# A change to a kernel

A Trainium2 kernel in raw Bass. Each change is traced through the code before it is run; then its result is given, and at the end why.

## The inputs

From the reference program:

~~~python
D_MODEL = 1024
BATCH = 1
SEQ = 256
DEPTH = 2
N_MEM = 256
RMS_EPS = 1e-6
N_SUBNORMS = 6
ML_HEADS = 4
ML_QK_DIM = D_MODEL // 2 // ML_HEADS
ML_V_DIM = D_MODEL // ML_HEADS
ML_CHUNK = 64
ML_GATE_CAP = 15.0
ML_IN_WIDTH = 2 * ML_HEADS * ML_QK_DIM + 2 * D_MODEL + 2 * ML_HEADS
SB_HEADS = 16
SB_HEAD_DIM = D_MODEL // SB_HEADS
SB_BLOCK = 128
XA_HEADS = 4
XA_HEAD_DIM = D_MODEL // XA_HEADS
D_FF = -(-8 * D_MODEL // (3 * 256)) * 256
N_ML_LAYERS = (DEPTH + 1) // 2
N_SB_LAYERS = DEPTH // 2
DEPTH_2 = 1
CHUNK = 64
Q_BLOCK = 128
EPS = 1e-6
HG_HEADS = 4
HG_DK = 128
HG_DV = 128
HG_WIDTH = HG_HEADS * HG_DK
FOX_HEADS = 8
FOX_DH = 64
FOX_WIDTH = FOX_HEADS * FOX_DH
MEM_HEADS = 4
MEM_DH = 128
MEM_WIDTH = MEM_HEADS * MEM_DH
N_BRANCH = 3
D_FF_2 = 2816
CONV_W = 3
IN_SPLITS = (HG_WIDTH, HG_WIDTH, HG_WIDTH, HG_WIDTH,
             FOX_WIDTH, FOX_WIDTH, FOX_WIDTH, FOX_HEADS,
             MEM_WIDTH, N_BRANCH * D_MODEL)
_drawn_inputs = setup_inputs
def setup_inputs(seed=0):
    out = dict(first_inputs(seed))
    for name, value in second_inputs(seed + 1).items():
        if name != "x":
            out[name + "_2"] = value
    return out
def setup_inputs(seed=0):
    import zlib
    import numpy as np
    out = dict(_drawn_inputs(seed))
    spreads = {}
    factors = {'ml_head_gain': 2.983,
     'mem_2': 2.677,
     'norm_mix_g_2': 8.0,
     'norm_mem_g_2': 8.0,
     'hgrn_lb_logits_2': 8.0,
     'hgrn_norm_g_2': 8.0,
     'fox_f_bias_2': 8.0,
     'fox_q_norm_g_2': 8.0,
     'fox_k_norm_g_2': 8.0,
     'mem_q_norm_g_2': 8.0,
     'mem_k_norm_g_2': 8.0,
     'norm_ffn_g_2': 8.0,
     'ffn_conv_b_2': 27.442}
    for name, (base, spread) in spreads.items():
        noise = np.random.default_rng([zlib.crc32(name.encode()), seed]).standard_normal(out[name].shape)
        drawn = base * np.exp(spread * noise) if base else spread * noise
        out[name] = __import__('jax').numpy.asarray(drawn.astype(out[name].dtype))
    for name, factor in factors.items():
        out[name] = (out[name] * factor).astype(out[name].dtype)
    return out
~~~

## The kernel

This version passes the check below. Parts that the changes do not touch are left out, as marked.

~~~python
from contextlib import ExitStack
import concourse.bass as bass
from concourse import mybir
ALU = mybir.AluOpType
ACT = mybir.ActivationFunctionType
AX = mybir.AxisListType
F32 = mybir.dt.float32
BF16 = mybir.dt.bfloat16
F32R = mybir.dt.float32r
U8 = mybir.dt.uint8
EPS = 1e-6
BIG = -1.0e30
D = 1024
NT = 2
FF = 2816
FT = FF // 128
NJ = FT // 2
# ... lines 18 to 31 stand in the diff
        1), ("am0", 1)),
        "ml_act": (("mlq1", 1), ("ml_ig", 1), ("ml_fg", 1), ("ml_lf", 1), ("mlk1", 1), ("ml_em", 1), ("lb_exp", 1)),
        "ml_dve": (("mlq0", 1), ("ml_b15", 1), ("ml_a", 1), ("ml_d", 1), ("ml_ng", 1), ("mlk0", 1), ("ml_acol", 1),
        ("lb_e", 1)),
        "m2_act": (("mk_act", 1), ("mv_act", 1), ("h_ln", 1), ("hi_act", 1), ("fq_act", 1), ("fk_act", 1), ("f_ln",
        1), ("h_A01", 1), ("fv_act", 1), ("mq_act", 1)),
        "m2_dve": (("mk_dve", 1), ("mv_dve", 1), ("h_k", 1), ("h_G", 1), ("hi_dve", 1), ("fq_dve", 1), ("fk_dve", 1),
        ("f_u", 1), ("f_min", 1), ("f_c", 1), ("f_ng", 1), ("fv_dve", 1), ("f_gq", 1), ("f_cc", 1), ("mq_dve", 1)),
        "heads_T": (("ya_T", 4), ("fqT_T", 4), ("fkT_T", 4), ("mkT_T", 4), ("mqT_T", 4)),
        "heads_a": (("fqT_a", 2), ("fkT_a", 2), ("mkT_a", 2), ("mqT_a", 2)),
        "heads_d": (("fqT_d", 2), ("fkT_d", 2), ("mkT_d", 2), ("mqT_d", 2)),
        "heads_n": (("fq_n", 2), ("fk_n", 2), ("mq_n", 2), ("mk_n", 2)),
}
class Piece:
    def __init__(self, n, of, raw, hi, lo):
        self.n, self.of, self.raw, self.hi, self.lo = n, of, raw, hi, lo
class Chunk:
    def __init__(self, n, src, view, pieces, tm_no, cut):
        self.n, self.src, self.view, self.pieces, self.tm_no, self.cut = n, src, view, pieces, tm_no, cut
        self.end = pieces[-1].n + 1
class Rows:
    def __init__(self, h, l, sem, need):
        self.h, self.l, self.sem, self.need, self.met = h, l, sem, need, 0
# ... lines 55 to 59 left out
def build_program(nc, I, out):
    ctx = ExitStack()
    with ctx:
        def sb(name, shape, dt=F32):
            return ctx.enter_context(nc.sbuf_tensor(name, shape, dt))
        ps = ctx.enter_context(nc.psum_tensor("ps", [128, 8, 512], F32))
# ... lines 66 to 70 left out
        RR = sb("RR", [128, 11264], F32R)
# ... lines 72 to 88 left out
        ar = sb("ar", [128, 13056])
        def reg(off, n):
            return ar[:, off:off + n]
        def rr(off, k):
            return RR[:, off:off + 256 * k].rearrange("p (k t) -> p k t", t=256)
        taken = [0]
        def stat(n):
            o = taken[0]
            taken[0] += n
            return st[:, o:o + n]
# ... lines 99 to 104 stand in the diff
        mem_n = [reg(5648, 2048).rearrange("p (t d) -> p t d", t=2), reg(6144, 2048).rearrange("p (t d) -> p t d", t=2)]
        def heads(x, n):
            return x.rearrange("p (h d) -> p h d", h=n)
        def two(x):
            return x.rearrange("p (a c) -> p a c", a=2)
        x2 = I["x"].rearrange("o (t p) d -> p (o t) d", p=128)
        m1 = I["mem"].rearrange("o (t p) d -> p (o t) d", p=128)
        m2 = I["mem_2"].rearrange("o (t p) d -> p (o t) d", p=128)
        o2 = out.rearrange("o (t p) d -> p (o t) d", p=128)
        def gain1(l, i):
# ... lines 115 to 119 left out
        C = {}
        order = []
        pieces = []
# ... lines 123 to 216 left out
        def end(name):
            return C[name].end
        S = {}
        for name in NAMES.split():
            S[name] = ctx.enter_context(nc.semaphore(name))
        before = {}
# ... lines 223 to 239 left out
        q3 = reg(0, 1024).rearrange("p (h t) -> p h t", h=4)
        k3 = reg(1024, 1024).rearrange("p (h t) -> p h t", h=4)
        V4 = reg(2048, 2064).rearrange("p (t h d) -> p t h d", t=2, h=4)
        DP = reg(4112, 1536).rearrange("p (h c) -> p h c", h=4)
        og = reg(5648, 2048).rearrange("p (t d) -> p t d", t=2)
        sq = reg(9488, 512)
        rows = reg(7696, 1792).rearrange("p (n t) -> p n t", t=256)
        ig, fg, spc, av, mv_, dv, ng = (rows[0:4, i, :] for i in range(7))
        xq = [reg(512 * i, 512).rearrange("p (k t) -> p k t", k=2) for i in range(3)]
        P_of = [[reg(b + 512 * i, 512).rearrange("p (t m) -> p t m", t=2) for i in range(3)] for b in (1536, 1536, 5120)]
# ... lines 250 to 255 stand in the diff
        Sp = [reg(6144 + 768 * i, 768).rearrange("p (h c) -> p h c", h=2) for i in range(3)]
        Aw = [reg(8448 + 768 * i, 768).rearrange("p (h c) -> p h c", h=2) for i in range(2)]
        Oh2 = [r[:, 0:2, :] for r in Hr] + [XTh[:, 6:8, :]]
        Ol2 = [r[:, 2:4, :] for r in Hr] + [XTl[:, 6:8, :]]
        mk = Vx[:, 0, :].rearrange("p (t d) -> p t d", t=2)
        mv = Vx[:, 1, :].rearrange("p (t d) -> p t d", t=2)
        hq, hf, hk, hG = (reg(1024 * i, 1024).rearrange("p (h t) -> p h t", h=4) for i in range(4))
        KQ = [reg(4096, 1024), reg(1024, 1024)]
        Am = reg(5120, 1024).rearrange("p (g t) -> p g t", g=8)
        A01 = reg(6144, 512).rearrange("p (h t) -> p h t", h=4)
        hi = reg(6656, 1024).rearrange("p (t d) -> p t d", t=2)
        hg = reg(7680, 1024).rearrange("p (t d) -> p t d", t=2)
        fq, fk, fv, mq = (reg(8704 + 1024 * i, 1024).rearrange("p (t d) -> p t d", t=2) for i in range(4))
        fl, fc = reg(12800, 256)[0:8, :], fcr[:, :]
# ... lines 270 to 272 left out
        sqa = [Kx[:, 4 * i:4 * i + 4, :].rearrange("p k t -> p (k t)") for i in range(2)] + [reg(7680, 1024), reg(5120, 1024)]
        hn_src = [(fq, 8), (fk, 8), (mq, 4), (mk, 4)]
        yah, yal, ybh, ybl, ych, ycl = (rr(4096 + 1024 * i, 4) for i in range(6))
        mkT = reg(3072, 1024).rearrange("p (k t) -> p k t", k=4)
# ... lines 277 to 279 left out
        PTf = reg(1536, 1536).rearrange("p (h c) -> p h c", h=4)
        mg = reg(8704, 2048).rearrange("p (t d) -> p t d", t=2)
        bt = reg(10752, 1024)
# ... lines 283 to 290 left out
        def tensor_program(pe):
            def fm(name, X, bank):
                for i, p in enumerate(C[name].pieces):
                    o = ps[:, bank, 256 * i:256 * i + 256]
                    pe.wait_ge(S["w_lo"], p.n + 1)
                    for k in range(8):
                        if X.met <= k:
                            pe.wait_ge(X.sem, X.need[k])
                            X.met = k + 1
                        pe.matmul(o, p.hi[:, k, :], X.h[:, k, :], start=k == 0, stop=False)
# ... lines 301 to 306 stand in the diff
                    r = slice(128 * t, 128 * t + 128)
                    if t and second:
                        pe.wait_ge(*at(*second))
                    for i, p in enumerate(C[name].pieces):
                        if not t:
                            pe.wait_ge(S["w_lo"], p.n + 1)
                        for k in range(2):
                            g = k0 + 2 * i + k
                            if X.met <= g:
                                pe.wait_ge(X.sem, X.need[g])
                                X.met = g + 1
                            pe.matmul(o, X.h[:, g, r], p.hi[:, k, :], start=g == 0, stop=False)
                            pe.matmul(o, X.h[:, g, r], p.lo[:, k, :], start=False, stop=False)
                            m = pe.matmul(o, X.l[:, g, r], p.hi[:, k, :], start=False, stop=g == K - 1)
                        if t:
                            m.then_inc(S["w_used"], 1)
                    if not t:
                        m.then_inc(S["tm_first"], 1)
            def gate_rows(name, X, bank, m, n):
                p, = C[name].pieces
                pe.wait_ge(S["w_lo"], p.n + 1)
# ... lines 328 to 333 left out
                t.then_inc(S["w_used"], 1)
            def turn(src, nk, sem, need, banks, done, own=False):
                for t in range(NT):
                    pe.wait_ge(*at(sem, need[t]))
# ... lines 338 to 354 left out
            def scores(l, h, q, k, nk):
# ... lines 356 to 360 left out
                m.then_inc(S["xs"], 1)
            def weights(l, h):
                pe.wait_ge(S["xp"], 4 * l + h + 1)
                if h:
                    pe.wait_ge(S["xt"], 4 * l + h)
# ... lines 366 to 369 left out
                s.then_inc(S["xw"], 1)
            def outputs(l, h, v, nk):
                pe.wait_ge(S["xt"], 4 * l + h + 1)
                if h:
                    pe.wait_ge(S["xo"], 4 * l + h)
# ... lines 375 to 379 left out
                s.then_inc(S["xv"], 1)
            def cross_attention(l, X, between):
                O = Rows(XTh, XTl, S["xo"], [4 * l + k // 2 + 1 for k in range(8)])
                for i in range(7):
                    if i < 4:
                        if i == 0:
                            pe.wait_ge(X.sem, X.need[2])
                        fm(f"xq{l}_{i}", X, i)
                    if 1 <= i < 5:
                        h = i - 1
                        if h < 2:
                            pe.wait_ge(S["K_act"], 2 * l + 2)
                            pe.wait_ge(S["K_dve"], 2 * l + 2)
                        else:
                            pe.wait_ge(S["xe"], 4 * l + h - 1)
                        pe.wait_ge(S["xq"], 4 * l + h + 1)
                        scores(l, h, xq[h % 3], Kx[:, 2 * h:2 * h + 2, :], 2)
                    if 2 <= i < 6:
                        if i == 2:
                            pe.wait_ge(S["V_dve"], 2 * l + 2)
                            if l:
                                pe.wait_ge(S["m_lo"], 16)
                        weights(l, i - 2)
                    if i >= 3:
                        if i == 3:
                            pe.wait_ge(S["V_act"], 2 * l + 2)
                        outputs(l, i - 3, Vx, 2)
                    if i in between:
                        between[i]()
                    if i in (4, 5):
                        out_chunk(f"xo{l}_", i - 4, O)
# ... lines 411 to 417 stand in the diff
                    pe.wait_ge(S["f_lo"], e)
                    h = Hr[j % 3]
                    pp = C[f"d{f}_{j}"].pieces
                    for i, t in ([(0, 0), (1, 0), (0, 1), (1, 1)] if last else [(0, 0), (0, 1), (1, 0), (1, 1)]):
                        p = pp[i]
                        if not t:
                            pe.wait_ge(S["w_lo"], p.n + 1)
                        r = slice(128 * t, 128 * t + 128)
                        for half in range(2):
                            o, c = ps[:, 2 * t + half, :], slice(512 * half, 512 * half + 512)
                            pe.matmul(o, h[:, i, r], p.hi[:, 0, c], start=j == 0 and i == 0, stop=False)
                            pe.matmul(o, h[:, i, r], p.lo[:, 0, c], start=False, stop=False)
                            m = pe.matmul(o, h[:, 2 + i, r], p.hi[:, 0, c], start=False, stop=last and i == 1)
                        if t:
                            m.then_inc(S["w_used"], 1)
# ... lines 433 to 444 stand in the diff
                down(NJ - 1)
            pe.wait_ge(S["g1_in"], 16)
            pe.wait_ge(*at("ident", 1))
            pe.transpose(ps[:, 6, 0:96], grows[0:96, 0, :], ident[0:96, 0:96]).then_inc(S["gains_T"], 1)
            X = norm_rows(0)
            pe.wait_ge(S["n_lo"], 3)
            fm("mlq0", X, 0)
            fm("mlq1", X, 1)
            gate_rows("mlg", X, 2, 4, 2)
            fm("mlk0", X, 3)
            pe.wait_ge(*at("mlq0", 1))
            fm("mlk1", X, 0)
# ... lines 457 to 464 left out
            m.then_inc(S["ml_cols"], 1)
# ... lines 466 to 468 left out
            for h in (1, 2, 3, 0):
# ... lines 470 to 476 left out
                pe.matmul(ps[:, b, 256:384], sel, ng[:, 128:256], start=False, stop=True,
                          skip_group_check=True).then_inc(S["ml_log"], 1)
            pe.wait_ge(S["ml_dec"], 4)
            pe.wait_ge(S["g2_in"], 13 * 16)
            pe.transpose(ps[:, 6, 0:53], grows[0:53, 1, :], ident[0:53, 0:53]).then_inc(S["gains_T"], 1)
            pe.wait_ge(S["gains"], 2)
# ... lines 483 to 486 left out
            pe.wait_ge(S["m_lo"], 4)
            for h in range(4):
                b = 4 + h
                pe.matmul(ps[:, b, 0:256], k3[:, h, 0:128], q3[:, h, :], start=True, stop=True)
                pe.matmul(ps[:, b, 256:384], k3[:, h, 128:256], q3[:, h, 128:256], start=True, stop=True).then_inc(S["ml_qk"], 1)
            pe.wait_ge(S["ml_p"], 4)
            mem_rows(0, 1)
            pe.wait_ge(S["mlv_act"], 1)
            tm("mlo0a", X, 0, 8, (1, 2), ("mlv_dve", 1))
            tm("mlo0b", X, 4, 8, (1, 2))
            pe.wait_ge(S["mlv_act"], 2)
# ... lines 498 to 500 left out
            pe.wait_ge(S["m_lo"], 8)
            pe.wait_ge(*at("v_ones", 1))
            for h in range(4):
                pe.matmul(ps[:, 4 + h, 0:257], DP[:, h, 0:128], V4[:, 0, h, 0:257], start=True, stop=True).then_inc(S["ml_num"], 1)
            pe.wait_ge(S["ml_og"], 4)
            keys(0, 0, 0, M)
            pe.wait_ge(S["ml_hs"], 1)
            for h in range(4):
                pe.matmul(ps[:, 4 + h, 0:257], DP[:, h, 128:256], V4[:, 0, h, 0:257], start=True, stop=False)
                pe.matmul(ps[:, 4 + h, 0:257], DP[:, h, 256:384], V4[:, 1, h, 0:257], start=False, stop=True).then_inc(S["ml_num"], 1)
            keys(0, 1, 1, M)
            pe.wait_ge(S["K_dve"], 1)
            keys(0, 2, 0, M)
            pe.wait_ge(S["ml_hs"], 2)
            values(0, 0, "a", M)
            pe.wait_ge(S["K_dve"], 2)
            pe.wait_ge(S["K_act"], 1)
            turn(xn, 8, "ml_z", (1, 2), (0, 1, 2, 3), "z_T")
            values(0, 0, "b", M)
            O = Rows(XTh, XTl, S["z_lo"], [k + 1 for k in range(8)])
            pe.wait_ge(S["z_lo"], 3)
            out_chunk("mlw", 0, O, ("z_lo", 7))
            out_chunk("mlw", 1, O, ("z_lo", 8))
            out_chunk("mlw", 2, O)
            out_chunk("mlw", 3, O)
            keys(0, 3, 5, M)
            pe.wait_ge(S["V_dve"], 1)
            pe.wait_ge(S["V_act"], 1)
            values(0, 1, "a", M)
            X = norm_rows(1)
            values(0, 1, "b", M)
            cross_attention(0, X, {})
            pe.wait_ge(S["xe"], 4)
            keys(1, 0, 4, M)
# ... lines 535 to 541 stand in the diff
            values(1, 0, "b", M)
            X = norm_rows(3)
            sb_O = Rows(Tiles([Hr[i // 2][:, i % 2, :] for i in range(6)] + [XTh[:, 6, :], XTh[:, 7, :]]),
                        Tiles([Hr[i // 2][:, 2 + i % 2, :] for i in range(6)] + [XTl[:, 6, :], XTl[:, 7, :]]),
                        S["sb_lo"], [k // 2 + 1 for k in range(8)])
            def sb_scores(p):
                for h in range(2):
                    o = ps[:, 4 + 2 * (p % 2) + h, :]
                    r = slice(64 * h, 64 * h + 64)
                    pe.matmul(o[:, 0:128], identb[:, :], mStr[:, :], start=True, stop=False, skip_group_check=True)
# ... lines 552 to 555 left out
                m.then_inc(S["sb_z"], 1)
            def sb_weights(p):
                pe.wait_ge(S["sb_sp"], p + 1)
# ... lines 559 to 564 left out
                m.then_inc(S["sb_w"], 1)
            def sb_values(p):
                c = 256 * (p % 2)
                pe.wait_ge(S["sb_a"], p + 1)
# ... lines 569 to 575 left out
                m.then_inc(S["sb_v"], 1)
            for i in range(10):
                if i == 0:
                    pe.wait_ge(X.sem, X.need[2])
# ... lines 580 to 582 left out
                    pe.wait_ge(S["V_dve"], 3)
                    pe.wait_ge(S["V_act"], 3)
# ... lines 585 to 589 left out
                if i == 2:
                    pe.wait_ge(S["sb_k"], 2)
                    fm("sbq2", X, 0)
                if i == 3:
                    pe.wait_ge(S["sbv_dve"], 1)
                    fm("sbk2", X, 1)
                    pe.wait_ge(S["sbv_act"], 1)
                    fm("sbq3", X, 2)
                if i == 4:
                    pe.wait_ge(S["sb_q"], 3)
                    tm("sbv1a", X, 0, 8, (0, 1), ("sb_k", 3))
                    tm("sbv1b", X, 4, 8, (0, 1))
                if i == 5:
                    pe.wait_ge(S["sb_q"], 4)
                    fm("sbk3", X, 2)
                if i == 6:
                    pe.wait_ge(S["sbv_act"], 2)
                    keys(1, 3, 1, M)
                if i == 7:
                    pe.wait_ge(S["sbv_dve"], 2)
                    out_chunk("sbo", 0, sb_O, ("sb_k", 4))
                if i < 8:
                    if i >= 2:
                        pe.wait_ge(S["sb_a"], i - 1)
                    if i % 2 == 0:
                        pe.wait_ge(S["sb_q"], i // 2 + 1)
                        pe.wait_ge(S["sb_k"], i // 2 + 1)
# ... lines 617 to 619 left out
                if i >= 2:
                    p = i - 2
                    if p % 4 == 0:
                        pe.wait_ge(S["sbv_dve"], p // 4 + 1)
                        pe.wait_ge(S["sbv_act"], p // 4 + 1)
                    if p >= 2 and p % 2 == 0:
                        pe.wait_ge(S["sb_lo"], p // 2)
                    sb_values(p)
            pe.wait_ge(S["K_act"], 4)
# ... lines 629 to 631 left out
            pe.wait_ge(S["g3_in"], 32)
            pe.transpose(ps[:, 4, 0:88], grows[0:88, 2, :], ident[0:88, 0:88]).then_inc(S["gains_T"], 1)
# ... lines 634 to 636 left out
            def mem2_half(part):
                if part == 0:
                    pe.wait_ge(S["V_dve"], 4)
                    pe.wait_ge(S["V_act"], 4)
                    pe.wait_ge(S["gains"], 3)
                else:
                    pe.wait_ge(S["m_lo"], 12)
# ... lines 644 to 655 left out
            pe.wait_ge(X.sem, X.need[2])
# ... lines 657 to 660 left out
            def level(j, i):
                n = 128 if i == 7 else 64
                b0 = 4 + 2 * (j % 2)
                if i == 7:
                    pe.wait_ge(*at("h_k", 1))
                    pe.wait_ge(S["h_q"], 2)
                    pair = [(k8[:, g, :], q8[:, g, :]) for g in range(8)]
                else:
                    pe.wait_ge(S["h_m1"], i + 1)
                    pe.wait_ge(S["h_m2"], i + 1)
# ... lines 671 to 673 left out
                    else:
                        pe.wait_ge(S["h_cp"], j - 1)
# ... lines 676 to 680 left out
                m.then_inc(S["h_A"], 1)
            pe.wait_ge(S["h_q"], 1)
# ... lines 683 to 795 left out
            for i in range(7):
                if i == 1:
                    pe.wait_ge(S["gate"], 3)
                    tm("gate3a", X, 0, 8, (0, 1), ("gate", 4))
                    tm("gate3b", X, 4, 8, (0, 1))
                if i == 2:
                    pe.wait_ge(S["gate"], 5)
                    tm("gate4a", X, 0, 8, (2, 3), ("gate", 6))
                    tm("gate4b", X, 4, 8, (2, 3))
                if i == 3:
                    pe.wait_ge(S["gate"], 7)
                    tm("gate5a", X, 0, 8, (0, 1), ("gate", 8))
                    tm("gate5b", X, 4, 8, (0, 1))
                if i == 4:
                    pe.wait_ge(S["gate"], 9)
                    tm("br00a", Ya, 0, 4, (2, 3), ("gate", 10))
                if i == 5:
                    pe.wait_ge(S["gate"], 11)
                    tm("br01a", Ya, 0, 4, (0, 1), ("gate", 12))
                if i == 6:
                    pe.wait_ge(S["mg0"], 1)
                    tm("br10a", Yb, 0, 4, (2, 3), ("mg0", 2))
                if 1 <= i < 5:
# ... lines 819 to 824 left out
                    if h >= 2:
                        pe.wait_ge(S["xe"], 8 + h - 1)
# ... lines 827 to 831 left out
            pe.wait_ge(S["mg0"], 4)
            tm("br20a", Yc, 0, 4, (1, 3), ("mt", 2))
            pe.wait_ge(S["mg0"], 3)
            tm("br11a", Yb, 0, 4, (0, 2), ("mt", 1))
            turn(mg[:, :, 0:512], 4, "mg", (3, 4), (4, 5, 6, 7), "mT_T", own=True)
            pe.wait_ge(S["mt"], 3)
            tm("br21a", Yc, 0, 4, (1, 3), ("mt", 4))
            Xm = Rows(XTh, XTl, S["mT_lo"], [k + 1 for k in range(8)])
            pe.wait_ge(S["mt"], 5)
            out_chunk("mo", 0, Xm, ("mt", 6))
            turn(mg[:, :, 512:1024], 4, "mg", (7, 8), (4, 5, 6, 7), "mT_T", own=True)
            pe.wait_ge(S["mt"], 7)
# ... lines 844 to 848 left out
        def scalar_program(act):
            made = [0]
            own = [0]
            def hi_to(n):
                while made[0] < min(n, len(pieces)):
# ... lines 854 to 856 left out
                    if p.n >= NSP:
                        act.wait_ge(S["w_used"], p.n - NSP + 1)
                    act.activation(p.hi, p.raw, ACT.Copy).then_inc(S["w_hi"], 1)
                    made[0] += 1
            def past(name):
                hi_to(end(name) + NSP)
            def step(i):
                own[0] += 1
                i.then_inc(S["act_step"], 1)
                return own[0]
            def squares(no):
                for t in range(NT):
                    if no == 0:
                        act.wait_ge(S[f"x_in{t}"], 16)
                    else:
                        act.wait_ge(S["resid"], 2 * no - 1 + t)
                    act.activation(xn[:, t, :], xr[:, t, :], ACT.Square, accum_out=n_st[no][t][0]).then_inc(S["n_sq"], 1)
            def mem_squares(i):
                for t in range(NT):
                    act.wait_ge(S[f"mem{i}_in{t}"], 16)
                    act.activation(mem_n[i][:, t, :], mem_tm[:, t, :], ACT.Square, accum_out=m_st[i][t][0]).then_inc(S["m_sq"], 1)
            def norm_hi(no, g):
                for k in range(8):
                    b, half = half_bank(k, (0, 1, 2, 3))
                    act.wait_ge(S["n_T"], 8 * no + k + (1 if half else 3))
                    if half:
                        act.wait_ge(S["n_lo"], 8 * no + k - 1)
                    act.activation(XTh[:, k, :], ps[:, b, 256 * half:256 * half + 256], ACT.Copy,
                                   scale=g[:, k:k + 1]).then_inc(S["n_hi"], 1)
            def mem_hi(i, part, g):
                for k in range(4):
                    b, half = half_bank(k, (6, 7))
                    act.wait_ge(S["m_T"], 8 * i + 4 * part + k + (1 if half else 3))
                    if half:
                        act.wait_ge(S["m_lo"], 8 * i + 4 * part + k - 1)
                    act.activation(memTh[:, 4 * part + k, :], ps[:, b, 256 * half:256 * half + 256], ACT.Copy,
                                   scale=g[:, 4 * part + k:4 * part + k + 1]).then_inc(S["m_hi"], 1)
            def post_squares(i, first, second):
                for t in range(NT):
                    sem, v = (first, second)[t]
                    act.wait_ge(*at(sem, v))
                    act.activation(heads(xn[:, t, :], 2), ps[:, 2 * t:2 * t + 2, :], ACT.Square,
                                   accum_out=pa_st[i][t][0]).then_inc(S["pa_sq"], 1)
            def evac(dst, name, bank, sem, t=1):
                act.wait_ge(*((S["w_used"], end(name)) if t else (S["tm_first"], C[name].tm_no)))
                act.activation(dst, ps[:, bank, :], ACT.Copy).then_inc(S[sem], 1)
            def through(dst, f, name, banks, sem):
                for t in range(NT):
                    act.wait_ge(*((S["w_used"], end(name)) if t else (S["tm_first"], C[name].tm_no)))
                    act.activation(dst(t), ps[:, banks[t], :], f).then_inc(S[sem], 1)
            def exps(l, h, scale):
                act.wait_ge(S["xm"], 4 * l + h + 1)
# ... lines 909 to 912 left out
                e.then_inc(S["xe"], 1)
            def weights(l, h):
                act.wait_ge(S["xw"], 4 * l + h + 1)
                act.activation(PT_of[l][h % 2], two(ps[:, 6, :]), ACT.Copy).then_inc(S["xt"], 1)
            def outputs(l, h, nk, dst):
                act.wait_ge(S["xv"], 4 * l + h + 1)
                act.activation(dst[:, h * nk:h * nk + nk, :].rearrange("p a t -> p (a t)"), ps[:, 7, 0:256 * nk],
                               ACT.Copy).then_inc(S["xo_hi"], 1)
            def cross_attention(l, between):
                for i in range(7):
                    if i < 4:
                        past(f"xq{l}_{i}")
                    if 1 <= i < 5:
                        exps(l, i - 1, 256.0 ** -0.5)
                    if 2 <= i < 6:
                        weights(l, i - 2)
                    if i >= 3:
                        outputs(l, i - 3, 2, XTh)
                    if i in between:
                        between[i]()
                    if i in (4, 5):
                        past(f"xo{l}_{i - 4}")
                past(f"xo{l}_2")
# ... lines 936 to 959 stand in the diff
                    act.activation(Hr[j % 3][:, 0:2, :].rearrange("p a t -> p (a t)"), f_prod[j % 2],
                                   ACT.Copy).then_inc(S["f_hi"], 1)
                    if j >= 2:
                        past(f"d{f}_{j - 2}")
                past(f"d{f}_{NJ - 2}")
            act.dma_start(grows[0:96, 0, :], I["norm_gains"].rearrange("l i (k p) -> (l i k) p", p=128)).then_inc(S["g1_in"], 16)
            act.dma_start(gb[0:4, 0:1], I["ml_b_gate"][:, 0:4].rearrange("o p -> p o")).then_inc(S["gb_in"], 16)
            act.dma_start(gb[0:4, 1:2], I["ml_b_gate"][:, 4:8].rearrange("o p -> p o")).then_inc(S["gb_in"], 16)
            act.wait_ge(*at("mhalf", 1))
            step(act.activation(junk, mhalf[:, :], ACT.Square))
            squares(0)
            hi_to(2)
            act.wait_ge(S["gains"], 1)
# ... lines 973 to 976 left out
            act.wait_ge(S["w_used"], end("mlq1"))
            act.activation(q3[:, 2:4, :], two(ps[:, 1, :]), ACT.Copy).then_inc(S["mlq1"], 1)
            past("mlg")
            act.wait_ge(S["w_used"], end("mlg"))
# ... lines 981 to 984 left out
            act.wait_ge(S["act_step"], step(act.activation(fg, fg, ACT.Exp, scale=-15.0)))
# ... lines 986 to 988 left out
            act.wait_ge(S["w_used"], end("mlk1"))
            act.activation(k3[:, 2:4, :], two(ps[:, 0, :]), ACT.Copy).then_inc(S["mlk1"], 1)
# ... lines 991 to 994 left out
            for n, h in enumerate((1, 2, 3, 0)):
                act.wait_ge(S["ml_log"], n + 1)
                act.activation(DP[:, h, 0:256], ps[:, 4 + h, 0:256], ACT.Exp, bias=acol[:, h:h + 1])
                act.activation(DP[:, h, 256:384], ps[:, 4 + h, 256:384], ACT.Exp, bias=acol[:, 8 + h:9 + h]).then_inc(S["ml_dec"], 1)
            act.wait_ge(S["tm_first"], C["mlv0b"].tm_no)
            act.activation(V4[:, 0, 0:2, 0:256], two(ps[:, 1, :]), ACT.Copy).then_inc(S["mlv_act"], 1)
            act.wait_ge(S["gains"], 2)
            mem_hi(0, 0, gain2(0))
            past("mlv1b")
            act.wait_ge(S["tm_first"], C["mlv1b"].tm_no)
            act.activation(V4[:, 0, 2:4, 0:256], two(ps[:, 3, :]), ACT.Copy).then_inc(S["mlv_act"], 1)
# ... lines 1006 to 1009 left out
            act.wait_ge(S["m_x"], 2)
# ... lines 1011 to 1013 left out
            for t in range(NT):
                act.wait_ge(S["ml_hs"], t + 1)
                for h in range(4):
                    if t or h:
                        act.wait_ge(S["h_sq"], 4 * t + h)
                    act.activation(sq[:, 0:256], heads(xn[:, t, :], 4)[:, h, :], ACT.Square,
                                   accum_out=h_st[t][0][:, h:h + 1]).then_inc(S["h_sq"], 1)
# ... lines 1021 to 1023 left out
            act.wait_ge(S["w_used"], end("K0_1"))
            act.activation(Kx[:, 2:4, :], two(ps[:, 1, :]), ACT.Copy).then_inc(S["K_act"], 1)
# ... lines 1026 to 1028 left out
            for k in range(8):
                b, half = half_bank(k, (0, 1, 2, 3))
                act.wait_ge(S["z_T"], k + (1 if half else 3))
                if half:
                    act.wait_ge(S["z_lo"], k - 1)
                act.activation(XTh[:, k, :], ps[:, b, 256 * half:256 * half + 256], ACT.Copy,
                               scale=g[:, k:k + 1]).then_inc(S["z_hi"], 1)
# ... lines 1036 to 1042 left out
            act.wait_ge(S["w_used"], end("K0_3"))
            act.activation(Kx[:, 6:8, :], two(ps[:, 5, :]), ACT.Copy).then_inc(S["K_act"], 1)
# ... lines 1045 to 1054 left out
            act.wait_ge(S["w_used"], end("K1_1"))
            act.activation(Kx[:, 2:4, :], two(ps[:, 5, :]), ACT.Copy).then_inc(S["K_act"], 1)
# ... lines 1057 to 1066 left out
            def sb_q(c):
                past(f"sbq{c}")
                act.wait_ge(S["w_used"], end(f"sbq{c}"))
                act.activation(qT[:, 2 * c:2 * c + 2, :], two(ps[:, (0, 2, 0, 2)[c], :]), ACT.Copy,
                               scale=0.125).then_inc(S["sb_q"], 1)
            for i in range(10):
# ... lines 1073 to 1090 left out
                if i == 6:
                    past("K1_3")
                    act.wait_ge(S["w_used"], end("K1_3"))
                    act.activation(Kx[:, 6:8, :], two(ps[:, 1, :]), ACT.Copy).then_inc(S["K_act"], 1)
                if i == 7:
                    past("sbo0")
                if i < 8:
                    b, s = 4 + 2 * (i % 2), Sp[i % 3]
                    act.wait_ge(S["sb_z"], i + 1)
# ... lines 1100 to 1227 left out
            def gate(i, banks):
                through(lambda t: sig(i, t), ACT.Sigmoid, f"gate{i}b", banks, "gate")
            def fox_outputs(g):
                act.wait_ge(S["fx_v"], g + 1)
                act.activation(ybh[:, 2 * g:2 * g + 2, :], two(ps[:, 4, :]), ACT.Copy).then_inc(S["yb_hi"], 1)
# ... lines 1233 to 1275 left out
            act.wait_ge(S["gains"], 3)
            feed_forward(2)
        def vector_program(dve):
            made = [0]
            own = [0]
            def lo_to(n):
                while made[0] < min(n, len(pieces)):
                    p = pieces[made[0]]
                    dve.wait_ge(S["w_hi"], p.n + 1)
                    dve.tensor_tensor(p.lo, p.raw, p.hi.bitcast(F32), ALU.subtract).then_inc(S["w_lo"], 1)
                    made[0] += 1
            def past(name):
                lo_to(end(name) + NSP)
            def step(i):
                own[0] += 1
                i.then_inc(S["dve_step"], 1)
                return own[0]
            def gain_columns(i):
                n, o, b = ((96, 0, 6), (53, 96, 6), (88, 149, 4))[i]
                dve.wait_ge(S["gains_T"], i + 1)
                dve.tensor_copy(gcol[:, o:o + n], ps[:, b, 0:n]).then_inc(S["gains"], 1)
            def normed(no):
                for t in range(NT):
                    dve.wait_ge(S["n_r"], 2 * no + t + 1)
                    dve.tensor_scalar(xn[:, t, :], xr[:, t, :], n_st[no][t][2], None, ALU.mult).then_inc(S["n_x"], 1)
            def mem_normed(i):
                for t in range(NT):
                    dve.wait_ge(S["m_r"], 2 * i + t + 1)
                    dve.tensor_scalar(mem_n[i][:, t, :], mem_tm[:, t, :], m_st[i][t][2], None, ALU.mult).then_inc(S["m_x"], 1)
            def rest(h, l, bank, half, g, sem, need, done):
                dve.wait_ge(*at(sem, need))
# ... lines 1307 to 1317 left out
            def post_add(i):
                for t in range(NT):
                    dve.wait_ge(S["pa_sq"], 2 * i + t + 1)
                    dve.wait_ge(S[f"row_in{i}"], 16)
                    dve.tensor_tensor(heads(xn[:, t, :], 2), ps[:, 2 * t:2 * t + 2, :], heads(grow[:, i % 4, :], 2),
                                      ALU.mult).then_inc(S["pa_m"], 1)
                    dve.wait_ge(S["pa_m"], 2 * i + t + 1)
                    dve.wait_ge(S["pa_r"], 2 * i + t + 1)
                    dve.scalar_tensor_tensor(xr[:, t, :], xn[:, t, :], pa_st[i][t][2], xr[:, t, :], ALU.mult,
                                             ALU.add).then_inc(S["resid"], 1)
            def plain_add(first, second):
                for t in range(NT):
                    dve.wait_ge(S[(first, second)[t][0]], (first, second)[t][1])
                    dve.tensor_tensor(heads(xr[:, t, :], 2), heads(xr[:, t, :], 2), ps[:, 2 * t:2 * t + 2, :],
                                      ALU.add).then_inc(S["resid"], 1)
            def pair(dst, name, bank, sem):
                dve.wait_ge(S["w_used"], end(name))
                dve.tensor_copy(dst, two(ps[:, bank, :])).then_inc(S[sem], 1)
            def first_tile(dst, name, bank, sem):
                dve.wait_ge(S["tm_first"], C[name].tm_no)
                dve.tensor_copy(dst, ps[:, bank, :]).then_inc(S[sem], 1)
            def soft(l, h, scale):
                nm, ns, sm, ri = xa_st[l][h]
                P = P_of[l][h % 3]
                dve.wait_ge(S["xs"], 4 * l + h + 1)
                dve.wait_ge(S["dve_step"], step(dve.tensor_reduce(nm, two(ps[:, 4 + h % 2, :]), AX.X, ALU.max, negate=True)))
                dve.tensor_scalar(ns, nm, scale, None, ALU.mult).then_inc(S["xm"], 1)
                dve.wait_ge(S["xe"], 4 * l + h + 1)
                dve.wait_ge(S["dve_step"], step(dve.reciprocal(ri, sm)))
                dve.tensor_tensor(P, P, ri.unsqueeze(2).to_broadcast([128, 2, 256]), ALU.mult).then_inc(S["xp"], 1)
            def outputs(l, h, nk, dh, dl):
                dve.wait_ge(S["xo_hi"], 4 * l + h + 1)
                dve.tensor_tensor(dl[:, h * nk:h * nk + nk, :].rearrange("p a t -> p (a t)"), ps[:, 7, 0:256 * nk],
                                  dh[:, h * nk:h * nk + nk, :].rearrange("p a t -> p (a t)").bitcast(F32),
                                  ALU.subtract).then_inc(S["xo"], 1)
            def cross_attention(l, between):
                for i in range(7):
                    if i < 4:
                        past(f"xq{l}_{i}")
                        pair(xq[i % 3], f"xq{l}_{i}", i, "xq")
                    if 1 <= i < 5:
                        soft(l, i - 1, 256.0 ** -0.5)
                    if i >= 3:
                        outputs(l, i - 3, 2, XTh, XTl)
                    if i in between:
                        between[i]()
                    if i in (4, 5):
                        past(f"xo{l}_{i - 4}")
                past(f"xo{l}_2")
            def feed_forward(f):
# ... lines 1368 to 1376 stand in the diff
                            dve.wait_ge(S["dve_step"], step(dve.scalar_tensor_tensor(
                                tmp[:, i, 1:256], a4[:, i, 0:255], taps(1, k), tmp[:, i, 1:256], ALU.mult, ALU.add)))
                            c = dve.scalar_tensor_tensor(tmp[:, i, 2:256], a4[:, i, 0:254], taps(0, k), tmp[:, i, 2:256],
# ... lines 1380 to 1387 stand in the diff
                                      ALU.subtract).then_inc(S["f_lo"], 1)
                    if j >= 2:
                        past(f"d{f}_{j - 2}")
                past(f"d{f}_{NJ - 2}")
            gain_columns(0)
            normed(0)
            lo_to(2)
            norm_lo(0, gain1(0, 0))
            lo_to(4)
            past("mlq0")
# ... lines 1398 to 1400 left out
            dve.wait_ge(S["gb_in"], 32)
            dve.tensor_scalar(b15[0:4, :], gb[0:4, 0:2], 1.0 / 15.0, None, ALU.mult).then_inc(S["ml_b15"], 1)
            dve.wait_ge(*at("ones", 1))
            dve.wait_ge(*at("ml_lf", 1))
            dve.wait_ge(S["dve_step"], step(dve.tensor_tensor_scan(spc, onesf[0:4, :], fg, 0.0, ALU.mult, ALU.add)))
            dve.scalar_tensor_tensor(av, ig, 15.0, spc, ALU.mult, ALU.add).then_inc(S["ml_a"], 1)
            dve.wait_ge(*at("ml_a", 1))
            dve.wait_ge(S["dve_step"], step(dve.tensor_tensor_scan(mv_, av, av, 0.0, ALU.max, ALU.max)))
            dve.tensor_tensor(dv, spc, mv_, ALU.subtract).then_inc(S["ml_d"], 1)
            dve.tensor_scalar(ng, mv_, -1.0, None, ALU.mult).then_inc(S["ml_ng"], 1)
# ... lines 1411 to 1416 left out
            dve.wait_ge(S["ml_cols"], 1)
            dve.tensor_copy(acol, ps[:, 4, 0:16]).then_inc(S["ml_acol"], 1)
            dve.wait_ge(S["w_used"], end("mlv0b"))
            dve.tensor_copy(V4[:, 1, 0:2, 0:256], two(ps[:, 2, :])).then_inc(S["mlv_dve"], 1)
# ... lines 1421 to 1424 left out
            for h in range(4):
                dve.wait_ge(S["ml_qk"], h + 1)
                dve.wait_ge(S["ml_dec"], 4)
                dve.scalar_tensor_tensor(DP[:, h, :], ps[:, 4 + h, 0:384], 128.0 ** -0.5, DP[:, h, :], ALU.mult,
                                         ALU.mult).then_inc(S["ml_p"], 1)
            dve.wait_ge(S["w_used"], end("mlv1b"))
            dve.tensor_copy(V4[:, 1, 2:4, 0:256], two(ps[:, 0, :])).then_inc(S["mlv_dve"], 1)
            mem_lo(0, 1, gain2(0))
            l0, l1 = gcol[:, 136:140], gcol[:, 140:144]
            dve.wait_ge(S["gains"], 2)
            dve.wait_ge(S["dve_step"], step(dve.tensor_tensor(lb_mx, l0, l1, ALU.max)))
# ... lines 1436 to 1438 left out
            dve.wait_ge(S["dve_step"], step(dve.tensor_tensor(lb_sum, lb_e[:, 0:4], lb_e[:, 4:8], ALU.add)))
            dve.wait_ge(S["dve_step"], step(dve.reciprocal(lb_sum, lb_sum)))
            dve.wait_ge(S["dve_step"], step(dve.tensor_tensor(lb, lb_e[:, 0:4], lb_sum, ALU.mult)))
# ... lines 1442 to 1444 left out
            for t in range(NT):
                dn, rd, dm = den_st[t]
                hs = heads(xn[:, t, :], 4)
                dve.wait_ge(S["ml_num"], 4 * t + 4)
                dve.wait_ge(S["dve_step"], step(dve.tensor_copy(dn, ps[:, 4:8, 256:257].rearrange("p h o -> p (h o)"))))
                dve.wait_ge(*at("ml_em", 1))
                dve.wait_ge(S["dve_step"], step(dve.scalar_tensor_tensor(dm, dn, -1.0, emc[:, 8 * t + 4:8 * t + 8],
                                                                         ALU.mult, ALU.max)))
                dve.wait_ge(S["dve_step"], step(dve.tensor_tensor(dn, dn, dm, ALU.max)))
                dve.wait_ge(S["dve_step"], step(dve.reciprocal(rd, dn)))
                dve.tensor_tensor(hs, ps[:, 4:8, 0:256], rd.unsqueeze(2).to_broadcast([128, 4, 256]),
                                  ALU.mult).then_inc(S["ml_hs"], 1)
                dve.wait_ge(S["h_r"], t + 1)
                dve.wait_ge(S["ml_og"], 4)
# ... lines 1459 to 1461 left out
                z.then_inc(S["ml_z"], 1)
# ... lines 1463 to 1502 left out
            def sb_k(c):
# ... lines 1504 to 1531 left out
                    dve.scalar_tensor_tensor(s, ps[:, b:b + 2, 0:384], 0.0, s, ALU.max, ALU.add).then_inc(S["sb_sp"], 1)
# ... lines 1533 to 1535 left out
                    dve.tensor_tensor(Ol2[p], two(ps[:, 3, :]), Oh2[p].bitcast(F32), ALU.subtract).then_inc(S["sb_lo"], 1)
# ... lines 1537 to 1585 left out
                dve.tensor_tensor(early(kq, L), early(kq, L), early(kflat, L), ALU.mult).then_inc(S["h_m1"], 1)
# ... lines 1587 to 1645 left out
            dve.tensor_tensor(kq7[:, :, 0, :], kq7[:, :, 0, :], k4[:, :, 0, :], ALU.mult).then_inc(S["h_m1"], 1)
# ... lines 1647 to 1656 left out
            dve.wait_ge(S["dve_step"], step(dve.scalar_tensor_tensor(fl, fl, 0.0, fc, ALU.min, ALU.subtract)))
# ... lines 1658 to 1664 left out
                dve.tensor_reduce(ho_st[t][0], heads(KQ[0][:, 512 * t:512 * t + 512], 4), AX.X, ALU.add).then_inc(S["ho_ss"], 1)
# ... lines 1666 to 1673 left out
                dve.tensor_tensor(hg[:, t, :], hg[:, t, :], o, ALU.mult).then_inc(S["h_z"], 1)
# ... lines 1675 to 1700 left out
                    dve.wait_ge(S["dve_step"], step(dve.tensor_reduce(m, ps[:, 4:8, cols[t]], AX.X, ALU.max)))
                    dve.wait_ge(S["dve_step"], step(dve.tensor_tensor(m, m, fcol, ALU.add)))
                    dve.tensor_tensor(m, fcol, m, ALU.subtract).then_inc(S["fx_m"], 1)
# ... lines 1704 to 1712 left out
                    dve.tensor_copy(PTf[:, h4, :], ps[:, 4 + h4, 0:384]).then_inc(S["fx_pd"], 1)
# ... lines 1714 to 1742 left out
                    dve.tensor_tensor(bt[:, 512 * t:512 * t + 512], ps[:, banks[t], :], sig(i, t), ALU.mult).then_inc(S["mt"], 1)
# ... lines 1744 to 1785 left out
                pool.wait_ge(S["pool_step"], step(pool.tensor_scalar(m, ss, 1.0 / cnt, EPS, ALU.mult, ALU.add)))
# ... lines 1787 to 1884 left out
                pool.tensor_tensor(kq, kq, late(qflat, 1 << i), ALU.mult).then_inc(S["h_m2"], 1)
            head_norm(0)
            pool.wait_ge(S["h_e"], 16)
            pool.tensor_tensor(kq7[:, :, 1, :], kq7[:, :, 1, :], q4[:, :, 1, :], ALU.mult).then_inc(S["h_m2"], 1)
# ... lines 1889 to 1900 left out
                    pool.tensor_tensor(dst, dst, bt[:, 512 * t:512 * t + 512], ALU.add).then_inc(S["mg"], 1)
# ... lines 1902 to 1951 left out
~~~

## The check

Each version is built for the chip and then run in the instruction-level simulator with its race detector on. The run must end, and the outputs must be finite and agree with the reference within bounds. A version can fail by a data race, a semaphore race, a deadlock, NaN or inf, wrong values, a read of memory that it has not written, or a refusal by the build. The simulator fills memory that was never written with NaN and refuses most reads of bytes that still belong to an earlier tile. The race detector takes semaphore waits and drains, with what follows from them, as order. Queue order serves between TensorE's matmuls and transposes, except in the row-tile case below; on another engine it does not order a compute instruction's write after an earlier compute instruction's read, whatever the distance. It also counts as data races, when nothing orders them, two engines on one PSUM bank and 32-partition quadrant, reads included; two matmuls from different row tiles of one tiling mode into one bank and quadrant; and two Pool instructions in which different Q7 cores both read or both write the same 16 partitions, the cores being counted from each operand's start partition. A wait on an engine's compute instruction covers its earlier compute instructions. Most reads of SBUF or PSUM bytes last written under another tensor's name are refused, padding included.

## Change 1, to the kernel above

~~~diff
--- before.py
+++ after.py
@@ -18,14 +18,14 @@
 NRAW = 3
 NSP = 4
 NAMES = """
-K_act K_dve V_act V_dve act_step constants dve_step f_act f_cols f_conv f_first f_hi f_lo f_prod f_tap2 fb_in
-fx_e fx_m fx_p fx_pa fx_pd fx_s fx_t fx_v g1_in g2_in g3_in gains gains_T gate gb_in h_A h_A01m h_cp h_d h_e
-h_f h_m1 h_m2 h_n h_o h_q h_r h_sq h_z heads_T heads_a heads_d heads_n hg_act hn_r hn_sq hn_ss ho_r ho_sq
-ho_ss m2_act m2_dve mT_T mT_hi mT_lo m_T m_hi m_lo m_r m_sq m_x mem0_in0 mem0_in1 mem1_in0 mem1_in1 mg mg0
-ml_act ml_cols ml_dec ml_dve ml_hs ml_log ml_num ml_og ml_p ml_qk ml_z mlv_act mlv_dve mt n_T n_hi n_lo n_r
-n_sq n_x out pa_m pa_r pa_sq pool_step resid row_in0 row_in1 row_in2 row_in3 row_in4 row_in5 sb_a sb_hi sb_k
-sb_ln sb_lo sb_q sb_sp sb_v sb_w sb_z sbv_act sbv_dve tm_first w_hi w_lo w_raw0 w_raw1 w_raw2 w_used x_in0
-x_in1 xe xm xo xo_hi xp xq xs xt xv xw ya_hi ya_lo yb_hi yb_lo z_T z_hi z_lo
+K_act K_dve V_act V_dve act_step constants dve_step f_act f_cols f_conv f_first f_gate f_hi f_lo f_prod
+f_tap2 f_up fb_in fx_e fx_m fx_p fx_pa fx_pd fx_s fx_t fx_v g1_in g2_in g3_in gains gains_T gate gb_in h_A
+h_A01m h_cp h_d h_e h_f h_m1 h_m2 h_n h_o h_q h_r h_sq h_z heads_T heads_a heads_d heads_n hg_act hn_r hn_sq
+hn_ss ho_r ho_sq ho_ss m2_act m2_dve mT_T mT_hi mT_lo m_T m_hi m_lo m_r m_sq m_x mem0_in0 mem0_in1 mem1_in0
+mem1_in1 mg mg0 ml_act ml_cols ml_dec ml_dve ml_hs ml_log ml_num ml_og ml_p ml_qk ml_z mlv_act mlv_dve mt n_T
+n_hi n_lo n_r n_sq n_x out pa_m pa_r pa_sq pool_step resid row_in0 row_in1 row_in2 row_in3 row_in4 row_in5
+sb_a sb_hi sb_k sb_ln sb_lo sb_q sb_sp sb_v sb_w sb_z sbv_act sbv_dve tm_first w_hi w_lo w_raw0 w_raw1 w_raw2
+w_used x_in0 x_in1 xe xm xo xo_hi xp xq xs xt xv xw ya_hi ya_lo yb_hi yb_lo z_T z_hi z_lo
 """
 SHARED = {
         "constants": (("mhalf", 1), ("ident", 1), ("identb", 1), ("masks", 3), ("ones", 3), ("levels", 1), ("v_ones",
@@ -99,6 +99,7 @@
         def stats(n):
             return [(stat(n), stat(n), stat(n)) for _ in range(NT)]
         XTh, XTl, memTh, memTl = rr(0, 8), rr(2048, 8), rr(4096, 8), rr(6144, 8)
+        XT2 = RR[:, 0:4096].rearrange("p (a k t) -> p k a t", a=2, t=256)
         Hr = [rr(8192 + 1024 * i, 4) for i in range(3)]
         grows = reg(12288, 384).rearrange("p (n c) -> p n c", n=3)
         mem_tm = reg(10240, 2048).rearrange("p (t d) -> p t d", t=2)
@@ -250,6 +251,7 @@
         PT_of = [[reg(b + 1536 + 512 * i, 512).rearrange("p (m t) -> p m t", m=2) for i in range(2)] for b in (1536, 1536, 5120)]
         f_tmp = [reg(512 * i, 512) for i in range(2)]
         f_prod = [reg(1024 + 512 * i, 512) for i in range(2)]
+        f_sum = [reg(2048 + 512 * i, 512) for i in range(2)]
         qT = reg(0, 2048).rearrange("p (k t) -> p k t", k=8)
         kT = reg(2048, 2048).rearrange("p (k t) -> p k t", k=8)
         Vs = reg(4096, 2048).rearrange("p (t d) -> p t d", t=2)
@@ -301,6 +303,18 @@
                         pe.matmul(o, p.hi[:, k, :], X.l[:, k, :], start=False, stop=False)
                         m = pe.matmul(o, p.lo[:, k, :], X.h[:, k, :], start=False, stop=k == 7)
                     m.then_inc(S["w_used"], 1)
+            def wide(p, X, bank):
+                pe.wait_ge(S["w_lo"], p.n + 1)
+                for k in range(8):
+                    if X.met <= k:
+                        pe.wait_ge(X.sem, X.need[k])
+                        X.met = k + 1
+                    for part in ("hi", "lo") if k == 0 else ("lo", "hi"):
+                        if part == "hi":
+                            m = pe.matmul(two(ps[:, bank, :]), p.hi[:, k, :], XT2[:, k, :, :], start=k == 0, stop=k == 7)
+                        else:
+                            pe.matmul(ps[:, bank, 0:256], p.lo[:, k, :], X.h[:, k, :], start=False, stop=False)
+                m.then_inc(S["w_used"], 1)
             def tm(name, X, k0, K, banks, second=None):
                 for t in range(NT):
                     o = ps[:, banks[t], :]
@@ -411,7 +425,6 @@
                 out_chunk(f"xo{l}_", 2, O)
                 out_chunk(f"xo{l}_", 3, O)
             def feed_forward(f, X):
-                act_done = "f_act" if f < 2 else "f_conv"
                 def down(j):
                     e = NJ * f + j + 1
                     last = j == NJ - 1
@@ -433,12 +446,16 @@
                         elif last and i == 1:
                             m.then_inc(S["f_first"], 1)
                 for j in range(NJ):
-                    if j >= 2:
-                        pe.wait_ge(S[act_done], NJ * (f if f < 2 else 0) + j - 1)
-                    fm(f"g{f}_{j}", X, 4 + 2 * (j % 2))
-                    if j >= 2:
-                        pe.wait_ge(S["f_prod"], NJ * f + j - 1)
-                    fm(f"u{f}_{j}", X, 5 + 2 * (j % 2))
+                    if j >= 1:
+                        pe.wait_ge(S["f_gate"], NJ * f + j)
+                    for i, p in enumerate(C[f"g{f}_{j}"].pieces):
+                        wide(p, X, 4 + i)
+                    if j >= 1:
+                        pe.wait_ge(S["f_up"], NJ * f + j)
+                    elif f == 0:
+                        pe.wait_ge(S["K_dve"], 4)
+                    for i, p in enumerate(C[f"u{f}_{j}"].pieces):
+                        wide(p, X, 6 + i)
                     if j >= 2:
                         down(j - 2)
                 down(NJ - 2)
@@ -535,7 +552,7 @@
             keys(1, 1, 5, M)
             X = norm_rows(2)
             keys(1, 2, 6, M)
-            pe.wait_ge(S["K_dve"], 4)
+            pe.wait_ge(S["K_dve"], 3)
             pe.wait_ge(S["K_act"], 3)
             feed_forward(0, X)
             values(1, 0, "a", M)
@@ -936,24 +953,22 @@
             def feed_forward(f):
                 def hidden(j):
                     e = NJ * f + j + 1
-                    b, tmp = 4 + 2 * (j % 2), f_tmp[j % 2]
-                    act.wait_ge(S["w_used"], end(f"g{f}_{j}"))
-                    if j >= 2:
-                        act.wait_ge(S["f_prod"], e - 2)
+                    tmp = f_tmp[j % 2]
+                    act.wait_ge(S["f_gate"], e)
                     if f < 2:
-                        act.activation(tmp, ps[:, b, :], ACT.Silu).then_inc(S["f_act"], 1)
+                        act.activation(tmp, f_sum[j % 2], ACT.Silu).then_inc(S["f_act"], 1)
                         return
                     for i in range(2):
                         k = 2 * j + i
-                        c = act.activation(two(tmp)[:, i, :], ps[:, b, 256 * i:256 * i + 256], ACT.Identity,
+                        c = act.activation(two(tmp)[:, i, :], two(f_sum[j % 2])[:, i, :], ACT.Identity,
                                            scale=taps(2, k), bias=taps(3, k))
                     c.then_inc(S["f_tap2"], 1)
                     act.wait_ge(S["f_conv"], j + 1)
                     act.activation(tmp, tmp, ACT.Gelu).then_inc(S["f_act"], 1)
                 for j in range(NJ):
                     past(f"g{f}_{j}")
+                    hidden(j)
                     past(f"u{f}_{j}")
-                    hidden(j)
                     act.wait_ge(S["f_prod"], NJ * f + j + 1)
                     if j >= 3:
                         act.wait_ge(S["w_used"], end(f"d{f}_{j - 3}"))
@@ -1368,9 +1383,11 @@
                 for j in range(NJ):
                     e = NJ * f + j + 1
                     past(f"g{f}_{j}")
+                    dve.wait_ge(S["w_used"], end(f"g{f}_{j}"))
+                    dve.tensor_reduce(two(f_sum[j % 2]), ps[:, 4:6, :].rearrange("p b (a t) -> p b t a", a=2), AX.X, ALU.add).then_inc(S["f_gate"], 1)
                     past(f"u{f}_{j}")
                     if f == 2:
-                        a4, tmp = two(ps[:, 4 + 2 * (j % 2), :]), two(f_tmp[j % 2])
+                        a4, tmp = two(f_sum[j % 2]), two(f_tmp[j % 2])
                         dve.wait_ge(S["f_tap2"], j + 1)
                         for i in range(2):
                             k = 2 * j + i
@@ -1380,8 +1397,10 @@
                                                          ALU.mult, ALU.add)
                         c.then_inc(S["f_conv"], 1)
                     dve.wait_ge(S["w_used"], end(f"u{f}_{j}"))
+                    dve.tensor_reduce(two(f_prod[j % 2]), ps[:, 6:8, :].rearrange("p b (a t) -> p b t a", a=2), AX.X, ALU.add).then_inc(S["f_up"], 1)
                     dve.wait_ge(S["f_act"], e)
-                    dve.tensor_tensor(f_prod[j % 2], ps[:, 5 + 2 * (j % 2), :], f_tmp[j % 2], ALU.mult).then_inc(S["f_prod"], 1)
+                    dve.wait_ge(S["f_up"], e)
+                    dve.tensor_tensor(f_prod[j % 2], f_prod[j % 2], f_tmp[j % 2], ALU.mult).then_inc(S["f_prod"], 1)
                     dve.wait_ge(S["f_hi"], e)
                     dve.tensor_tensor(Hr[j % 3][:, 2:4, :].rearrange("p a t -> p (a t)"), f_prod[j % 2],
                                       Hr[j % 3][:, 0:2, :].rearrange("p a t -> p (a t)").bitcast(F32),
~~~

### Trace

1. Hunks in order.
 - `NAMES`: adds semaphores `f_gate` and `f_up`.
 - `XT2`: a view of `RR[:, 0:4096]`, indexed k, a, t, over `XTh` and `XTl`.
 - `f_sum`: two 512-wide slots at `ar` 2048 and 2560.
 - `wide`: a new matmul form, one PSUM bank per piece.
 - PE `feed_forward`: gate in banks 4 and 5, up in 6 and 7; waits on `f_gate` and `f_up`, plus `K_dve` 4 for f == 0. `act_done` is removed.
 - PE before feed-forward 0: `K_dve` 4 becomes 3.
 - ACT `feed_forward`: `hidden(j)` waits `f_gate`, reads `f_sum`, and moves between `past(g)` and `past(u)`.
 - DVE `feed_forward`: a `tensor_reduce` of banks 4:6 into `f_sum` between the two `past` calls; the convolution reads `f_sum`; a reduce of banks 6:8 into `f_prod`, then an in-place multiply.

2. `XT2` and `wide`. `"p (a k t) -> p k a t"` with a=2, t=256 gives k=8 and address 2048a + 256k + t. a=0 is `XTh = rr(0, 8)` and a=1 is `XTl = rr(2048, 8)`, so the bytes are right. The output `two(ps[:, bank, :])` is 512 fp32, one bank. At k=0 the "hi" product runs first with `start=True`, covering all 512 columns; "lo" then adds on columns 0:256. At k=7 "hi" runs last with `stop=True`. Adding the halves gives hi·Xh + lo·Xh + hi·Xl, the three products of `fm`. The Trainium skill's PSUM page says `first_mm` clears the whole bank's bits; each bank holds one group, so nothing is lost.

3. Are both halves of X ready? `pe.wait_ge(X.sem, X.need[k])` precedes the first use of each k, as in `fm`, which also read `X.l[:, k, :]`. The read set is unchanged.

4. Banks at the first trip of f=0. `keys(1, 0, 4, M)`, `keys(1, 1, 5, M)` and `keys(1, 2, 6, M)` fill 4, 5 and 6. ACT empties K1_1 from bank 5, the third `K_act`. K1_0 and K1_2 are the third and fourth `K_dve`. The gate needs 4 and 5, covered by `K_dve` 3 and `K_act` 3; the up banks start after `pe.wait_ge(S["K_dve"], 4)`. Bank 7 last held cross-attention outputs, and `out_chunk` waits on `xo` for them. Closed.

5. Reuse from trip to trip. At j=1 the gate waits `f_gate` ≥ 11f+1, the reduce of j=0. Up waits `f_up` ≥ 11f+1 likewise. At j=10 the values are 11f+10. Both counters gain 11 per feed-forward, so the numbers agree.

6. Same-engine write after read on `f_prod[j % 2]`. The DVE subtract of trip j-2 reads it; the reduce of trip j writes it. That reduce waits `w_used` of u_j, whose matmul waited `f_up` of trip j-1, issued on DVE after that subtract. A wait on a compute instruction covers its engine's earlier compute instructions, so it is ordered. The ACT read for `f_hi` is covered by `dve.wait_ge(S["f_hi"], e)`. `f_sum[j % 2]`: the Silu of j-2 is covered by the `f_act` wait in trip j-2. For f=2 the convolution's DVE reads are covered through `f_gate` of trip j-1 and `w_used` of g_j.

7. `f_tmp`: the old `f_prod` wait e-2 is gone. ACT now waits `f_gate` e, issued on DVE after the `f_prod` multiply of j-1, which covers the reader at j-2. The multiply waits `f_up` e before reading `f_prod`. The reduces are fp32, PSUM to SBUF, with one input. Closed.

8. ACT and DVE order for f<2. `past(name)` is `hi_to(end(name) + NSP)` on ACT and `lo_to(end(name) + NSP)` on DVE, with NSP = 4. PE uses g_j (two pieces), then u_j (two), and `w_used` follows that order, so end(u_j) = end(g_j) + 2. Call end(g_j) E. ACT `past(g)` makes hi pieces up to count E+4; DVE `past(g)` makes the matching lo pieces. DVE then waits `w_used` E, reduces and increments `f_gate`. ACT `hidden(j)` needs only `f_gate`, finishes, and runs `past(u)` to E+6. DVE `past(u)` waits `w_hi` up to E+6 and gets it. No cycle for f=0 or 1.

9. The same for f=2. ACT `hidden(j)` issues the two Identity activations, increments `f_tap2`, then stops at `act.wait_ge(S["f_conv"], j + 1)`. Only after `hidden(j)` does it reach `past(f"u{f}_{j}")`. DVE increments `f_gate` and enters `past(f"u{f}_{j}")` before its `if f == 2:` block, where `c.then_inc(S["f_conv"], 1)` stands. Its lo loop has `dve.wait_ge(S["w_hi"], p.n + 1)` for pieces E+4 and E+5, needing `w_hi` E+5 and E+6. Can ACT have made these already?

10. On ACT, `w_hi` comes only from `hi_to`, whose count after `past(g)` is E+4. At j=0 an unseen earlier call could in principle have gone further. At j=1 the printed loop decides: the earlier calls are `past(u_0)`, up to end(u_0)+4 = end(g_1)+2, then `past(g_1)` up to end(g_1)+4. No call in between reaches +6; the `past(d)` call starts at j=2. So `w_hi` stays at E+4 while DVE wants E+5.

11. Does the cap `min(n, len(pieces))` help? u2_1 is followed by g2_2, u2_2 and many down pieces, so the list does not end there. Can DVE get past? It runs its queue in order, so `f_conv` cannot be issued before `past(u)` ends. ACT likewise cannot make hi pieces before `f_conv`. The cycle is: ACT waits `f_conv` from DVE; DVE waits `w_hi` from ACT. The code before had both `past` calls ahead of `hidden(j)` on ACT, so the pieces existed before the wait on `f_conv`.

12. Remaining place: `f_sum` at `ar` 2048:3072 overlies P of cross-attention 0 and `kT`. Both are finished by PE reads that come before the `w_used` the reduce waits on. Pool's lines are mostly left out; nothing printed puts a live access there.

13. Ranking: feed-forwards 0 and 1 complete on the printed waits. In feed-forward 2, ACT and DVE wait on each other in the first trips on every schedule, independent of timing. The forecast is that the run never ends, stopping at `f_conv` against `w_hi`.

Verdict before the run: it deadlocks (chance of passing: 3 in 100).

### Result

The version deadlocked.

~~~text
DeadlockException: Deadlock detected!
simulate(): machine quiescent with 13 timeline(s) still parked — deadlock:
  Core 0: DVE waits for ACT, ACT waits for DVE.
  Core 0: DVE is stuck at I-4160 (TensorTensor, kernel.py:1300): w_hi (Sem220) is 352 and must be >= 353. ACT I-2172 (Activation, kernel.py:876) would add 1, but comes 2 instructions after I-2169, where ACT is stuck; 59 more instructions would add to it.
  Core 0: ACT is stuck at I-2169 (Activation, kernel.py:967): f_conv (Sem109) is 0 and must be >= 1. DVE I-4169 (TensorScalarPtr, kernel.py:1396) would add 1, but comes 5 instructions after I-4160, where DVE is stuck; 10 more instructions would add to it.
  Core 0: PE is stuck at I-11771 (EventSe
~~~

## Trying a fix

Step 9 found it. The run places it in trip 0: DVE's `past(u)` stands at `w_hi` 352 and needs 353, while ACT stands at `f_conv` 0 of 1. Moving DVE's `past(u)` behind the convolution breaks this and keeps the change's order on ACT.

~~~diff
--- before.py
+++ after.py
@@ -1386,5 +1386,4 @@
                     dve.wait_ge(S["w_used"], end(f"g{f}_{j}"))
                     dve.tensor_reduce(two(f_sum[j % 2]), ps[:, 4:6, :].rearrange("p b (a t) -> p b t a", a=2), AX.X, ALU.add).then_inc(S["f_gate"], 1)
-                    past(f"u{f}_{j}")
                     if f == 2:
                         a4, tmp = two(f_sum[j % 2]), two(f_tmp[j % 2])
@@ -1397,4 +1396,5 @@
                                                          ALU.mult, ALU.add)
                         c.then_inc(S["f_conv"], 1)
+                    past(f"u{f}_{j}")
                     dve.wait_ge(S["w_used"], end(f"u{f}_{j}"))
                     dve.tensor_reduce(two(f_prod[j % 2]), ps[:, 6:8, :].rearrange("p b (a t) -> p b t a", a=2), AX.X, ALU.add).then_inc(S["f_up"], 1)
~~~

The convolution then needs only `f_gate` and `f_tap2`, so `f_conv` comes before ACT's `past(u)`. PE's up pieces already have their lo parts from `past(g)`, which runs four ahead, so no new cycle is seen. For f < 2 the order is unchanged. The risk left is a fault later in feed-forward 2 that the deadlock hid, such as a left-out access to the `f_sum` bytes. Chance of passing: 88 in 100.

The patched version passed the check.

The run confirms that feed-forward 2 ends with right values and that no race on the `f_sum` bytes was hidden; the patched version was not run on a chip. The patch cures the cycle. It gives up DVE making the lo pieces of `past(u)` ahead of the convolution in feed-forward 2 and keeps every other line of the change. Putting ACT's `past(u)` back before `hidden(j)` is another place (not run), at the cost of the change's order there.

## Why change 1 failed

A wait inside a queue holds back everything behind it. So whatever the partner engine needs from this queue before it can issue the awaited increment has to stand ahead of that wait. This follows from the two engines' program order and the `NSP` = 4 lead of `past`. Before the change, both `past` calls on ACT preceded `hidden(j)`, so the hi pieces that DVE's `past(u)` asks for were already made when ACT came to wait for `f_conv`.

A chip would hang too (not run): the code closes the cycle, and the Trainium skill's hang-debugging page lists an unsatisfiable set of semaphore waits as a cause of hangs.

The trace in hindsight. The forecast of a deadlock was right, and steps 9 to 11 decided it. Step 10 left j = 0 open because "an unseen earlier call could in principle have gone further" and argued from j = 1; the run stopped already at j = 0. The piece order in step 8 and the `K_dve` counts in step 4 rest on left-out lines, and step 12 leaves Pool's lines open. Step 12's list of what shares the `f_sum` bytes is also short: the printed views `V4`, `hk`, `PTf` and P of cross-attention 1 cover them too. The failing run settles that feed-forwards 0 and 1 do not deadlock. The patched version settles, for the simulator, `wide`, the reduces and the accesses to `f_sum`.

To carry over. When a change moves increments behind a cross-engine wait on one engine, check in each branch whether the partner engine waits for any of them ahead of the increment that the wait needs. For prefetching calls like `past`, compare the count already made with the count that the partner demands.
